# A change to a kernel

A Trainium2 kernel in raw Bass for eight cores. Each change is traced through the code before it is run; then its result is given, and at the end why.

## The inputs

From the reference program:

~~~python
D_MODEL = 1024
BATCH = 16
SEQ = 2048
DEPTH = 1
CHUNK = 64
Q_BLOCK = 128
NORM_EPS = 1e-6
NEG_INF = -1e30
DIFF_HEAD_DIM = 64
DIFF_HEADS = D_MODEL // (2 * DIFF_HEAD_DIM)
DIFF_V_DIM = 2 * DIFF_HEAD_DIM
DIFF_ROT_DIM = DIFF_HEAD_DIM // 4
ROPE_THETA = 500000.0
MLA_HEADS = 8
MLA_NOPE_DIM = 64
MLA_ROPE_DIM = 32
MLA_V_DIM = 64
MLA_Q_LORA = 3 * D_MODEL // 8
MLA_KV_LORA = D_MODEL // 4
MLA_ROPE_THETA = 10000.0
FFN_HIDDEN = ((8 * D_MODEL + 3 * 256 - 1) // (3 * 256)) * 256
PLE_DIM = 256
IN_SPLITS = (
    2 * DIFF_HEADS * DIFF_HEAD_DIM,
    2 * DIFF_HEADS * DIFF_HEAD_DIM,
    DIFF_HEADS * DIFF_V_DIM,
    MLA_Q_LORA,
    MLA_KV_LORA,
    MLA_ROPE_DIM,
    D_MODEL,
    D_MODEL,
)
IN_COLS = sum(IN_SPLITS)
IN_SPLIT_POINTS = [int(c) for c in np.cumsum(IN_SPLITS)[:-1]]
def setup_inputs(seed: int = 0) -> dict:
    key = jax.random.key(seed)
    ks = jax.random.split(key, 32)
    f32 = jnp.float32
    def nrm(k, shape, scale):
        return jax.random.normal(k, shape, f32) * scale
    def gain(k, shape):
        return 1.0 + 0.05 * jax.random.normal(k, shape, f32)
    L, D = DEPTH, D_MODEL
    return {
        "x": nrm(ks[0], (BATCH, SEQ, D), 1.0),
        "p": nrm(ks[1], (DEPTH, BATCH, SEQ, PLE_DIM), 1.0),
        "attn_norm": gain(ks[2], (L, D)),
        "w_in": nrm(ks[3], (L, D, IN_COLS), D ** -0.5),
        "b_gate": nrm(ks[4], (L, 2, D), 0.1),
        "lam_q1": nrm(ks[5], (L, DIFF_HEAD_DIM), 0.1),
        "lam_k1": nrm(ks[6], (L, DIFF_HEAD_DIM), 0.1),
        "lam_q2": nrm(ks[7], (L, DIFF_HEAD_DIM), 0.1),
        "lam_k2": nrm(ks[8], (L, DIFF_HEAD_DIM), 0.1),
        "diff_subln": gain(ks[9], (L, DIFF_V_DIM)),
        "w_o_diff": nrm(ks[10], (L, DIFF_HEADS * DIFF_V_DIM, D), (DIFF_HEADS * DIFF_V_DIM) ** -0.5),
        "q_norm": gain(ks[11], (L, MLA_Q_LORA)),
        "w_uq": nrm(ks[12], (L, MLA_Q_LORA, MLA_HEADS * (MLA_NOPE_DIM + MLA_ROPE_DIM)), MLA_Q_LORA ** -0.5),
        "kv_norm": gain(ks[13], (L, MLA_KV_LORA)),
        "w_ukv": nrm(ks[14], (L, MLA_KV_LORA, MLA_HEADS * (MLA_NOPE_DIM + MLA_V_DIM)), MLA_KV_LORA ** -0.5),
        "w_o_mla": nrm(ks[15], (L, MLA_HEADS * MLA_V_DIM, D), (MLA_HEADS * MLA_V_DIM) ** -0.5),
        "w_out": nrm(ks[16], (L, D, D), D ** -0.5),
        "ffn_norm": gain(ks[17], (L, D)),
        "w_ffn_gate": nrm(ks[18], (L, D, FFN_HIDDEN), D ** -0.5),
        "w_ffn_up": nrm(ks[19], (L, D, FFN_HIDDEN), D ** -0.5),
        "w_ffn_down": nrm(ks[20], (L, FFN_HIDDEN, D), FFN_HIDDEN ** -0.5),
        "ple_norm": gain(ks[21], (L, D)),
        "w_ple_gate": nrm(ks[22], (L, D, D), D ** -0.5),
        "b_ple_gate": nrm(ks[23], (L, D), 0.1),
        "w_ple": nrm(ks[24], (L, PLE_DIM, D), PLE_DIM ** -0.5),
        "final_norm": gain(ks[25], (D,)),
    }
~~~

## The kernel

This version passes the check below. Parts that the changes do not touch are left out, as marked.

~~~python
import math
from contextlib import ExitStack
import numpy as np
import ml_dtypes
import concourse.bass as bass
import concourse.mybir as mybir
from concourse.bass_utils import run_bass_kernel_spmd
F32 = mybir.dt.float32
BF16 = mybir.dt.bfloat16
AF = mybir.ActivationFunctionType
ALU = mybir.AluOpType
AX = mybir.AxisListType
NCORES = 8
SEQ_PER_CORE = 2
SQ = 2048
D = 1024
NT = 16
# ... lines 18 to 28 left out
SPANS = [(i,) for i in range(8)] + [(0, 1), (2, 3), (4, 5, 6)]
# ... lines 30 to 32 left out
class Banks:
    def __init__(self):
        self.n = [0] * len(SPANS)
        self.filled = [0] * len(SPANS)
        self.at = {}
        self.user = {}
    def begin(self, key, r, counted=True):
        before = sorted({self.user[b] for b in SPANS[r] if b in self.user})
        self.n[r] += 1
        self.filled[r] += counted
        self.at[key] = (r, self.filled[r], self.n[r])
        for b in SPANS[r]:
            self.user[b] = (r, self.n[r])
        return before
def build_program(nseq=SEQ_PER_CORE):
# ... lines 48 to 50 left out
    x_d = din("x", [nseq, SQ, D])
    p_d = din("p", [nseq, SQ, 256])
    y_d = nc.dram_tensor("y", [nseq, SQ, D], F32, kind="ExternalOutput").ap()
    w_in_d = din("w_in", [D, IN_COLS])
    w_od_d = din("w_o_diff", [1024, D])
# ... lines 56 to 58 left out
    w_om_d = din("w_o_mla", [512, D])
    w_out_d = din("w_out", [D, D])
    w_g_d = din("w_ffn_gate", [D, FF])
    w_u_d = din("w_ffn_up", [D, FF])
    w_d_d = din("w_ffn_down", [FF, D])
    w_pg_d = din("w_ple_gate", [D, D])
    w_pl_d = din("w_ple", [256, D])
    g_attn_d = din("attn_norm", [D])
    g_ffn_d = din("ffn_norm", [D])
    g_ple_d = din("ple_norm", [D])
    g_fin_d = din("final_norm", [D])
    b_ple_d = din("b_ple_gate", [D])
# ... lines 71 to 77 left out
    tab_d = din("rope_tabs", [4, 128, SQ])
# ... lines 79 to 81 left out
    G = ExitStack()
    with G:
        arena = G.enter_context(nc.sbuf_tensor("arena", [128, 207872 // 2], BF16))
        abase = nc.lookup_mloc(arena).addr
        def at(name, off, shape, dt):
            return nc.alloc_sbuf_tensor_at(name, list(shape), dt, offset=abase + off)
# ... lines 88 to 110 left out
        nstat = const("nstat", [128, 64], F32)
# ... lines 112 to 114 left out
        hT = at("hT", R0, [128, 8, SQ], BF16)
        odT = at("odT", R0 + 32768, [128, 8, SQ], BF16)
        latT = odT
        omT = at("omT", R0 + 65536, [128, 4, SQ], BF16)
        x1 = at("x1", R0, [128, NT, D], F32)
        Z = R0 + 81920
        gbcA = at("gbcA", Z, [128, D], F32)
        hnA = [at("hnA%d" % i, Z + 4096 + 2048 * i, [128, D], BF16) for i in range(2)]
        junkA = at("junkA", Z + 8192, [128, D], BF16)
        xsA = [at("xsA%d" % i, Z + 10240 + 4096 * i, [128, D], F32) for i in range(3)]
        z = Z
# ... lines 126 to 133 left out
        Ct = zat("Ct", [128, SQ], F32)
        St = zat("St", [128, SQ], F32)
        Vbuf = zat("Vbuf", [128, 8704], BF16)
        QT = [zat("QT%d" % i, [128, SQ], BF16) for i in range(2)]
        KT = [zat("KT%d" % i, [128, SQ], BF16) for i in range(2)]
# ... lines 139 to 143 left out
        odn = [zat("odn%d" % i, [128, 4, 128], BF16) for i in range(2)]
        omn = [zat("omn%d" % i, [128, 4, 64], BF16) for i in range(2)]
        rsq = zat("rsq", [128, 512], F32)
        rstd = zat("rstdl", [128, 512], F32)
        assert z <= 207872, z
        latf = [Vbuf[:, j * 1024:(j + 1) * 1024].bitcast(F32) for j in range(5)]
        sqs = [Vbuf[:, 5120 + j * 512:5120 + (j + 1) * 512] for j in range(5)]
        Vm = Vbuf[:, 0:16 * 8 * 66].rearrange("p (t h d) -> p t h d", t=16, h=8)
        Vd = Vbuf[:, 0:16 * 4 * 130].rearrange("p (t h d) -> p t h d", t=16, h=4)
# ... lines 153 to 160 stand in the diff
        hid = at("hid", R0 + 65536, [128, NF, 1024], BF16)
        sg = [at("sg%d" % i, Z + 32768 + 2048 * i, [128, 512], F32) for i in range(3)]
        g0 = R0 + 65536
        pT = at("pT", g0, [128, 2, SQ], BF16)
        pin = [at("pin%d" % i, g0 + 8192 + 1024 * i, [128, 256], F32) for i in range(2)]
        pbf = [at("pbf%d" % i, g0 + 10240 + 512 * i, [128, 256], BF16) for i in range(2)]
        bbc = at("bbc", g0 + 11264, [128, D], F32)
        gfb = at("gfb", g0 + 15360, [128, D], F32)
        gt = [[at("gt%d%d" % (k, i), g0 + 19456 + 2048 * (3 * i + k), [128, 512], F32) for k in range(3)]
              for i in range(2)]
        junkG = at("junkG", g0 + 31744, [128, D], BF16)
        ys = [at("ys%d" % i, g0 + 33792 + 4096 * i, [128, D], F32) for i in range(2)]
        gbcG = at("gbcG", g0 + 41984, [128, D], F32)
        hnG = [at("hnG%d" % i, Z + 32768 + 2048 * i, [128, D], BF16) for i in range(2)]
        junkN = at("junkN", Z + 36864, [128, D], BF16)
        gbc = {"A": gbcA, "E": gbcE, "G": gbcG}
        hns = {"A": hnA, "E": hnE, "G": hnG}
        junks = {"A": junkA, "E": junkE, "G": junkN}
        NORM = {"A": 0, "E": 1, "G": 2}
        psum = G.enter_context(nc.psum_tensor("ps", [128, 4096], F32))
        ptr_bf = psum[:, 3584:4096].bitcast(BF16)
        accd = psum[:, 2048:3584].rearrange("p (b n) -> p b n", b=3)[:, :, 0:387].rearrange("p b (k d) -> p b k d", k=3)
        def bk(b):
            return psum[:, b * 512:(b + 1) * 512]
# ... lines 185 to 188 left out
        def sem(name):
            return G.enter_context(nc.semaphore(name))
        full = [sem("full%d" % i) for i in range(11)]
        back = [sem("back%d" % i) for i in range(11)]
        wfull = [sem("wfull%d" % i) for i in range(3)]
        d_const = sem("d_const")
        d_gbc = sem("d_gbc")
        d_xsA = [sem("d_xsA%d" % i) for i in range(3)]
        d_xsD = [sem("d_xsD%d" % i) for i in range(2)]
# ... lines 198 to 208 left out
        n_rstd = sem("n_rstd")
        n_hn = sem("n_hn")
# ... lines 211 to 217 left out
        c_mg = sem("c_mg")
# ... lines 219 to 234 left out
        for s in range(nseq):
# ... lines 236 to 244 left out
            for nh in range(2):
                plan_load(("wo", s, nh), 1)
            for half in range(2):
                for fb in range(11):
                    plan_load(("gu", s, half, fb), 2)
                for nq in range(4):
                    plan_load(("dn", s, half, nq), 1)
            for nh in range(2):
                plan_load(("pg", s, nh), 1)
# ... lines 254 to 269 left out
        def w_gu(s, half, fb):
            return parts(("gu", s, half, fb), (8, 256), (8, 256))
# ... lines 272 to 335 left out
        def pe_prog(e):
            def use(key, b, counted=True):
                for r, n in B.begin(key, b, counted):
                    e.wait_ge(back[r], n)
# ... lines 340 to 342 left out
            def transposes(key, s, st, t):
                T = (s * 3 + NORM[st]) * NT + t
                use(key, TRP)
                e.wait_ge(n_hn, T + 1)
                src = hns[st][t % 2]
                for c in range(8):
                    i = e.transpose(out=ptr_bf[:, c * 128:(c + 1) * 128], in_=src[:, c * 128:(c + 1) * 128],
                                    identity=ident[:])
                i.then_inc(full[TRP], 1)
            def pe_norm(s, st):
                for t in range(NT):
                    transposes(("n" + st, s, t), s, st, t)
            def wait_tile(key):
                b, _, n = B.at[key]
                e.wait_ge(back[b], n)
# ... lines 358 to 427 left out
            def beside(s, kind, what):
# ... lines 429 to 431 left out
                elif what[0] == "mp":
                    _, h, tb = what
                    cs = slice(tb * 512, (tb + 1) * 512)
# ... lines 435 to 452 left out
                elif what[0] == "dp":
                    _, h, tb, n, part = what
                    cs = slice(tb * 512, (tb + 1) * 512)
# ... lines 456 to 461 left out
                    for c in range(4 * part, 4 * part + 4):
                        ins = e.matmul(bk(b), lhsT=wx[:, c, :], rhs=hT[:, c, cs], start=c == 0, stop=c == 7)
# ... lines 464 to 473 left out
            def pe_attn(s, g):
# ... lines 475 to 480 left out
                def score(k):
# ... lines 482 to 487 left out
                    for kt, q0, col in tiles:
                        for m in range(1 if kind == "m" else 2):
                            rows = slice(0, 96) if kind == "m" else slice(64 * m, 64 * m + 64)
# ... lines 491 to 497 left out
                        if diag and kind == "d":
                            for m in range(2):
                                ins = masked(pair(r)[:, 512 * m + col:512 * m + 512], slice(64 * m, 64 * m + 64), 0)
                    ins.then_inc(full[r], 1)
                def meet(k):
                    h, qt, first, last, tiles = st[k]
# ... lines 504 to 532 left out
            def pe_c(s):
                k = 0
                for j in range(8):
                    wga, wgb, wod, wom = w_c(s, j)
                    wait_w(("c", s, j))
                    for tb in range(NB):
                        cs = slice(tb * 512, (tb + 1) * 512)
# ... lines 540 to 542 left out
                        for n, (wx, src, nk) in enumerate(((wga, hT, 8), (wgb, hT, 8), (wod, odT, 8), (wom, omT, 4))):
                            if n == 2 and j == 0 and tb:
                                wait_tile(("fin", s, "d", 7, tb))
# ... lines 546 to 549 left out
                    w_last[("c", s, j)] = B.at[("c", s, j, 3, 3)][:2]
            def pe_d(s):
                wo = [parts(("wo", s, nh), (8, 512))[0] for nh in range(2)]
                wait_w(("wo", s, 0))
                wait_w(("wo", s, 1))
                for t in range(NT):
                    if t % 4 == 0:
                        e.wait_ge(c_mg, s * 32 + 28 + t // 4 + 1)
                    for nh in range(2):
# ... lines 559 to 564 stand in the diff
                k = 0
                for half in range(2):
                    for fb in range(11):
                        wg, wu = w_gu(s, half, fb)
                        wait_w(("gu", s, half, fb))
                        for fc in range(2):
                            for tbh in range(2):
                                tb = 2 * half + tbh
                                cs = slice(tb * 512, (tb + 1) * 512)
                                if fb == 0 and fc == 0:
                                    for t in range(4 * tb, 4 * tb + 4):
                                        wait_tile(("nE", s, t))
                                for n, wx in enumerate((wg, wu)):
                                    b = RING[k % 7]
                                    k += 1
# ... lines 580 to 585 stand in the diff
                        wait_w(("dn", s, half, nq))
                        for tl in range(8):
                            if nq == 0 and tl % 4 == 0:
                                wait_tile(("gu", s, half, 10, 1, tl // 4, 1))
                            b = RING[k % 7]
                            k += 1
                            use(("dn", s, half, nq, tl), b)
                            group(bk(b)[:, 0:256], [(hid[:, f, tl * 128:(tl + 1) * 128], wd[:, f, :]) for f in range(NF)],
                                  full[b])
                        w_last[("dn", s, half, nq)] = B.at[("dn", s, half, nq, 7)][:2]
            def pe_g(s):
                pe_norm(s, "G")
                for t in range(NT):
                    use(("pt", s, t), TRP)
                    e.wait_ge(p_bf, s * NT + t + 1)
                    for c in range(2):
                        ins = e.transpose(out=ptr_bf[:, c * 128:(c + 1) * 128], in_=pbf[t % 2][:, c * 128:(c + 1) * 128],
                                          identity=ident[:])
                    ins.then_inc(full[TRP], 1)
                wpg = [parts(("pg", s, nh), (8, 512))[0] for nh in range(2)]
# ... lines 606 to 610 left out
                for t in range(NT):
                    ts_ = slice(t * 128, (t + 1) * 128)
                    for nh in range(2):
                        ns = slice(nh * 512, (nh + 1) * 512)
                        b = RING[k % 7]
                        use(("pg", s, t, nh), b)
                        wait_tile(("pt", s, t))
                        group(bk(b), [(h2T[:, c, ts_], wpg[nh][:, c, :]) for c in range(8)], full[b])
                        b = RING[(k + 1) % 7]
                        k += 2
                        use(("pl", s, t, nh), b)
                        group(bk(b), [(pT[:, c, ts_], wpl[:, c, ns]) for c in range(2)], full[b])
                for nh in range(2):
                    w_last[("pg", s, nh)] = B.at[("pg", s, NT - 1, nh)][:2]
                w_last[("pl", s)] = B.at[("pl", s, NT - 1, 1)][:2]
            e.wait_ge(d_const, 160)
            e.wait_ge(c_dve, 2)
            for s in range(nseq):
                pe_norm(s, "A")
                pe_latents(s)
                pe_vm(s)
                pe_attn(s, 0)
                for g in range(2):
                    pe_vd(s, g)
# ... lines 635 to 641 stand in the diff
            own = 0
            def filled(key):
                b, n, _ = B.at[key]
                e.wait_ge(full[b], n)
                return b
# ... lines 647 to 654 stand in the diff
                            e.wait_ge(d_xsA[t % 3], xs_count(s, t))
                            src = xsA[t % 3][:]
                        else:
                            gone(("d", s, t, 1) if st == "E" else ("dn", s, 1, 3, 7))
                            src = x1[:, t, :]
                        if T >= 16:
                            e.wait_ge(n_hn, T - 15)
                        if T:
                            e.wait_ge(n_sq, T)
# ... lines 664 to 673 stand in the diff
                        b = filled(("lat", s, tb, j))
                        if j == 0 and s * NB + tb:
                            e.wait_ge(l_lat, (s * NB + tb) * 5)
                        e.activation(out=latf[j], in_=bk(b), func=AF.Copy)
                        e.activation(out=sqs[j], in_=bk(b), func=AF.Square).then_inc(back[b], 1)
                    for n, nrm in enumerate((384.0, 256.0)):
                        b = filled(("ssq", s, tb, n))
                        e.wait_ge(l_lat, (s * NB + tb) * 5 + (0, 3)[n])
                        e.activation(out=rsq[:], in_=bk(b), func=AF.Sqrt, scale=1.0 / nrm, bias=EPS).then_inc(back[b], 1)
            def act_vm(s):
                e.wait_ge(l_lat, (s + 1) * 20)
                for t in range(0, NT, 2):
                    b = filled(("vm", s, t))
                    e.activation(out=Vm[:, t, :, 0:64], in_=bk(b).rearrange("p (h d) -> p h d", h=8),
                                 func=AF.Copy).then_inc(back[b], 1)
            def act_attn(s, g):
                kind, _ = GROUPS[g]
                for k, (h, qt, _, _, tiles) in enumerate(ST[g], step0(s, g)):
                    r = filled(("sc", k))
# ... lines 693 to 700 left out
                    e.activation(out=p, in_=sc, func=AF.Exp, scale=SC_M if kind == "m" else SC_D).then_inc(back[r], 1)
            def act_vd(s, g):
                for t in range(0, NT, 2):
                    b = filled(("vd", s, g, t))
                    e.activation(out=Vd[:, t, :, 0:128], in_=bk(b).rearrange("p (h d) -> p h d", h=4),
                                 func=AF.Copy).then_inc(back[b], 1)
            def act_c(s):
                for j in range(8):
                    for tb in range(NB):
                        K = s * 32 + j * 4 + tb
                        if K >= 2:
                            e.wait_ge(c_mg, K - 1)
                        for n in range(2):
                            b = filled(("c", s, j, tb, n))
                            e.activation(out=mc[K % 2][n][:], in_=bk(b), func=AF.Sigmoid,
                                         bias=vecs[:, 8 * n + j:8 * n + j + 1]).then_inc(back[b], 1)
            def act_f(s):
                before = []
                for half in range(2):
                    for fb in range(11):
                        for fc in range(2):
                            for tbh in range(2):
                                b = filled(("gu", s, half, fb, fc, tbh, 0))
                                if len(before) >= 3:
# ... lines 725 to 730 stand in the diff
                    e.activation(out=pT[:, :, t * 128:(t + 1) * 128],
                                 in_=ptr_bf[:, 0:256].rearrange("p (c t) -> p c t", c=2),
                                 func=AF.Copy).then_inc(back[b], 1)
                for t in range(NT + 1):
                    if t < NT:
                        for nh in range(2):
                            n = (s * NT + t) * 2 + nh
                            gone(("pg", s, t, nh))
                            e.activation(out=gt[n % 2][1][:], in_=gt[n % 2][0][:], func=AF.Sigmoid).then_inc(g_sig, 1)
                    if t > 0:
                        T = s * NT + t - 1
                        e.wait_ge(g_x3, 2 * (T + 1))
                        if T >= 16:
                            e.wait_ge(q_y, T - 15)
                        if T:
                            e.wait_ge(q_sq, T)
                        c = 4 * (T % 16)
                        e.activation(out=junkG[:], in_=x1[:, t - 1, :], func=AF.Square,
                                     accum_out=stat[:, c:c + 1]).then_inc(q_sq, 1)
            e.wait_ge(c_lam, 1)
# ... lines 751 to 757 stand in the diff
                for g in range(2):
# ... lines 759 to 767 stand in the diff
            def filled(key):
                b, n, _ = B.at[key]
                e.wait_ge(full[b], n)
                return b
            def gone(key):
                b, _, n = B.at[key]
                e.wait_ge(back[b], n)
            def chain(ins):
                nonlocal own
# ... lines 777 to 798 stand in the diff
                    e.wait_ge(full[b], n)
                e.memset(wslot[loads[("lat", s)][0]][:, 5120:6144], 0.0).then_inc(z_kr, 1)
                e.wait_ge(d_tab, (4 * s + 2) * 16)
                for tb in range(NB):
                    cs = slice(tb * 512, (tb + 1) * 512)
                    b = filled(("lat", s, tb, 5))
                    e.tensor_tensor(out=ubf[tb % 2][:], in0=bk(b), in1=St[:, cs], op=ALU.mult)
                    e.tensor_tensor(out=rt1[tb % 2][:], in0=bk(b), in1=Ct[:, cs], op=ALU.mult).then_inc(back[b], 1)
                    b = filled(("krp", s, tb))
                    gone(("lat", s, tb, 5))
                    for i in range(2):
                        ins = e.tensor_tensor(out=KT[i][64:96, cs], in0=bk(b)[64:96, :], in1=rt1[tb % 2][64:96, :],
                                              op=ALU.add)
                    ins.then_inc(back[b], 1)
                    for n, (js, col) in enumerate((((0, 1, 2), 16), ((3, 4), 19))):
                        gone(("ssq", s, tb, n))
                        chain(e.reciprocal(out=rstd[:], in_=rsq[:]))
                        for i, j in enumerate(js):
                            e.scalar_tensor_tensor(out=latT[:, j, cs], in0=latf[j], scalar=vecs[:, col + i:col + i + 1],
                                                   in1=rstd[:], op0=ALU.mult, op1=ALU.mult).then_inc(l_lat, 1)
            def dve_vm(s):
                e.wait_ge(l_lat, (s + 1) * 20)
                e.memset(Vm[:, :, :, 64:65], 1.0).then_inc(v_one, 1)
                for t in range(1, NT, 2):
                    b = filled(("vm", s, t))
                    e.tensor_copy(out=Vm[:, t, :, 0:64],
                                  in_=bk(b).rearrange("p (h d) -> p h d", h=8)).then_inc(back[b], 1)
            nu = 0
            def finish(s, kind, h, qt):
                b = filled(("fin", s, kind, h, qt))
                src = bk(b).bitcast(BF16)
                qs = slice(qt * 512, (qt + 1) * 512)
                if kind == "m":
                    ro = 64 * (h % 2)
                    e.tensor_copy(out=omT[ro:ro + 64, h // 2, qs], in_=src[ro:ro + 64, 0:512]).then_inc(back[b], 1)
                else:
                    e.tensor_scalar(out=odT[:, h, qs], in0=src[:, 0:512], scalar1=vecs[:, 21:22], scalar2=None,
                                    op0=ALU.mult).then_inc(back[b], 1)
            def beside(s, kind, what):
                nonlocal nu
                if what[0] == "fin":
                    finish(s, kind, *what[1:])
                elif what[0] == "mp":
                    _, h, tb = what
                    cs = slice(tb * 512, (tb + 1) * 512)
                    b = filled(("kn", s, h, tb))
                    e.tensor_copy(out=KT[h % 2][0:64, cs], in_=bk(b)[0:64, :]).then_inc(back[b], 1)
                    b = filled(("uq", s, h, tb))
                    e.tensor_tensor(out=ubf[nu % 2][0:96, :], in0=bk(b)[0:96, :], in1=St[0:96, cs], op=ALU.mult)
                    e.tensor_tensor(out=rt1[nu % 2][0:96, :], in0=bk(b)[0:96, :], in1=Ct[0:96, cs],
                                    op=ALU.mult).then_inc(back[b], 1)
                elif what[0] == "mr":
                    _, h, tb = what
                    cs = slice(tb * 512, (tb + 1) * 512)
                    b = filled(("mr", s, h, tb))
                    gone(("uq", s, h, tb))
                    e.tensor_tensor(out=QT[h % 2][0:96, cs], in0=bk(b)[0:96, :], in1=rt1[nu % 2][0:96, :],
                                    op=ALU.add).then_inc(back[b], 1)
                    nu += 1
                elif what[0] == "dp":
                    _, h, tb, n, part = what
                    if part:
                        cs = slice(tb * 512, (tb + 1) * 512)
                        b = filled(("dp", s, h, tb, n))
                        if (h, tb, n) == (0, 0, 0):
                            e.wait_ge(d_tab, (4 * s + 4) * 16)
                        e.tensor_tensor(out=ubf[nu % 2][:], in0=bk(b), in1=St[:, cs], op=ALU.mult)
                        e.tensor_tensor(out=rt1[nu % 2][:], in0=bk(b), in1=Ct[:, cs], op=ALU.mult).then_inc(back[b], 1)
                else:
                    _, h, tb, n = what
                    cs = slice(tb * 512, (tb + 1) * 512)
                    b = filled(("dr", s, h, tb, n))
                    gone(("dp", s, h, tb, n))
                    e.tensor_tensor(out=(KT, QT)[n][h % 2][:, cs], in0=bk(b), in1=rt1[nu % 2][:],
                                    op=ALU.add).then_inc(back[b], 1)
                    nu += 1
            def dve_attn(s, g):
# ... lines 876 to 878 left out
                def block(k):
# ... lines 880 to 882 left out
                    if kind == "m":
# ... lines 884 to 886 left out
                        if n % 32 >= 2:
                            filled(("fin", s, "m", (n % 32 - 2) // 4, (n - 2) % 4))
                        e.tensor_tensor(out=omn[n % 2][:], in0=accm(a)[:, :, 0:64],
                                        in1=rc.unsqueeze(2).broadcast_to([128, 4, 64]),
                                        op=ALU.mult).then_inc(back[a], 1)
                    else:
                        e.reciprocal(out=rcs[:, 0:6].rearrange("p (b k) -> p b k", b=2), in_=accd[:, 0:2, :, 128])
                        chain(e.reciprocal(out=rcs[:, 6:8], in_=accd[:, 2, 0:2, 128]))
                        e.tensor_tensor(out=onm[:, 0:6, :].rearrange("p (b k) d -> p b k d", b=2),
                                        in0=accd[:, 0:2, :, 0:128],
                                        in1=rcs[:, 0:6].rearrange("p (b k) -> p b k", b=2).unsqueeze(3).broadcast_to(
                                            [128, 2, 3, 128]), op=ALU.mult)
                        e.tensor_tensor(out=onm[:, 6:8, :], in0=accd[:, 2, 0:2, 0:128],
                                        in1=rcs[:, 6:8].unsqueeze(2).broadcast_to([128, 2, 128]),
                                        op=ALU.mult).then_inc(back[AC], 1)
                def part(what, h, qt):
                    n = s * 32 + h * 4 + qt
                    c = 4 * (n % 4)
                    if what == "sum":
                        gone(("acc", s, "d", h, qt))
                        chain(e.scalar_tensor_tensor(out=odf[:], in0=onm[:, 4:8, :], scalar=neglam, in1=onm[:, 0:4, :],
                                                     op0=ALU.mult, op1=ALU.add))
                        chain(e.tensor_tensor(out=onm[:, 0:4, :], in0=odf[:], in1=odf[:], op=ALU.mult))
                        e.tensor_reduce(out=fstat[:, c:c + 4], in_=onm[:, 0:4, :], axis=AX.X, op=ALU.add).then_inc(f_var, 1)
                    else:
                        e.wait_ge(f_rs, n + 1)
                        if n % 32 >= 2:
                            filled(("fin", s, "d", (n % 32 - 2) // 4, (n - 2) % 4))
                        e.scalar_tensor_tensor(out=odn[n % 2][:], in0=odf[:], scalar=1.0 - LAM_INIT,
                                               in1=fstat[:, 32 + c:36 + c].unsqueeze(2).broadcast_to([128, 4, 128]),
                                               op0=ALU.mult, op1=ALU.mult).then_inc(f_out, 1)
# ... lines 918 to 927 left out
            def dve_vd(s, g):
                e.memset(Vd[:, :, :, 128:129], 1.0).then_inc(v_one, 1)
                for t in range(1, NT, 2):
                    b = filled(("vd", s, g, t))
                    e.tensor_copy(out=Vd[:, t, :, 0:128],
                                  in_=bk(b).rearrange("p (h d) -> p h d", h=4)).then_inc(back[b], 1)
# ... lines 934 to 936 left out
            def dve_c(s):
                for j in range(8):
                    for tb in range(NB):
# ... lines 940 to 942 left out
                            for h, qt in ORDER[2][1]:
                                finish(s, "d", h, qt)
                        for n, (gate, out) in enumerate(((sa, m1), (sb, m2))):
                            gone(("c", s, j, tb, n))
                            b = filled(("c", s, j, tb, 2 + n))
                            e.tensor_tensor(out=out[:], in0=bk(b), in1=gate[:], op=ALU.mult).then_inc(back[b], 1)
                        gone(("c", s, j, tb, 2))
                        gone(("c", s, j, tb, 3))
# ... lines 951 to 963 stand in the diff
                    for fb in range(11):
                        for fc in range(2):
                            for tbh in range(2):
                                gone(("gu", s, half, fb, fc, tbh, 0))
                                b = filled(("gu", s, half, fb, fc, tbh, 1))
# ... lines 969 to 974 stand in the diff
                            b = filled(("dn", s, half, nq, tl))
                            e.tensor_tensor(out=x1[:, t, nq * 256:(nq + 1) * 256], in0=bk(b)[:, 0:256],
                                            in1=x1[:, t, nq * 256:(nq + 1) * 256], op=ALU.add).then_inc(back[b], 1)
            def dve_g(s):
                for t in range(NT):
                    e.wait_ge(d_pin[t % 2], 16 * (8 * s + t // 2 + 1))
                    if t >= 2:
                        filled(("pt", s, t - 2))
                    e.tensor_copy(out=pbf[t % 2][:], in_=pin[t % 2][:]).then_inc(p_bf, 1)
                    if t % 2:
                        b = filled(("pt", s, t))
                        e.tensor_copy(out=pT[:, :, t * 128:(t + 1) * 128],
                                      in_=ptr_bf[:, 0:256].rearrange("p (c t) -> p c t", c=2)).then_inc(back[b], 1)
                e.wait_ge(d_bbc, 32 * (s + 1))
                for t in range(NT + 1):
                    if t < NT:
                        for nh in range(2):
                            n = (s * NT + t) * 2 + nh
                            ns = slice(nh * 512, (nh + 1) * 512)
                            g1, g2, g3 = gt[n % 2]
                            b = filled(("pg", s, t, nh))
                            if n >= 2:
                                e.wait_ge(g_sig, n - 1)
                            e.tensor_tensor(out=g1[:], in0=bk(b), in1=bbc[:, ns], op=ALU.add).then_inc(back[b], 1)
                            e.wait_ge(g_sig, n + 1)
                            b = filled(("pl", s, t, nh))
                            e.tensor_tensor(out=g3[:], in0=bk(b), in1=g2[:], op=ALU.mult).then_inc(back[b], 1)
                            gone(("pl", s, t, nh))
                            e.tensor_tensor(out=x1[:, t, ns], in0=x1[:, t, ns], in1=g3[:], op=ALU.add).then_inc(g_x3, 1)
                    if t > 0:
                        T = s * NT + t - 1
                        c = 4 * (T % 16)
                        e.wait_ge(q_rstd, T + 1)
                        if T >= 2:
                            e.wait_ge(d_y[T % 2], 16 * (T // 2))
                        e.scalar_tensor_tensor(out=ys[T % 2][:], in0=x1[:, t - 1, :], scalar=stat[:, c + 2:c + 3],
                                               in1=gfb[:], op0=ALU.mult, op1=ALU.mult).then_inc(q_y, 1)
# ... lines 1012 to 1014 left out
            e.tensor_tensor(out=lprod[:, 0, :], in0=lamt[:, 0, :], in1=lamt[:, 1, :], op=ALU.mult)
            chain(e.tensor_tensor(out=lprod[:, 1, :], in0=lamt[:, 2, :], in1=lamt[:, 3, :], op=ALU.mult))
            e.tensor_reduce(out=lsm[:, 0:2], in_=lprod[:], axis=AX.X, op=ALU.add).then_inc(c_lam, 1)
            e.wait_ge(as_, 1)
            chain(e.tensor_tensor(out=lsm[:, 4:5], in0=lsm[:, 3:4], in1=lsm[:, 2:3], op=ALU.subtract))
            chain(e.tensor_scalar(out=lsm[:, 5:6], in0=lsm[:, 4:5], scalar1=-LAM_INIT, scalar2=None, op0=ALU.add))
            for s in range(nseq):
                dve_norm(s, "A", hT)
                dve_latents(s)
                dve_vm(s)
                dve_attn(s, 0)
                for g in range(2):
                    dve_vd(s, g)
# ... lines 1028 to 1034 stand in the diff
        def pool_prog(e):
            own = 0
            def block_rstd(s, h):
                nonlocal own
                for n in range(s * 32 + h * 4, s * 32 + h * 4 + 4):
                    c = 4 * (n % 4)
                    e.wait_ge(f_var, n + 1)
                    e.tensor_scalar(out=fstat[:, 16 + c:20 + c], in0=fstat[:, c:c + 4], scalar1=1.0 / 128, scalar2=EPS,
                                    op0=ALU.mult, op1=ALU.add).then_inc(ps, 1)
# ... lines 1044 to 1047 left out
            def rstd_of(st, c, got, n, done):
                nonlocal own
                e.wait_ge(got, n)
                e.tensor_scalar(out=st[:, c + 1:c + 2], in0=st[:, c:c + 1], scalar1=1.0 / D, scalar2=EPS, op0=ALU.mult,
                                op1=ALU.add).then_inc(ps, 1)
# ... lines 1053 to 1056 left out
            def pool_norm(s, st):
                for t in range(NT):
                    T = (s * 3 + NORM[st]) * NT + t
                    rstd_of(nstat, 4 * (T % 16), n_sq, T + 1, n_rstd)
            def load(key, *pairs):
                slot, _, before = loads[key]
                if before is not None:
                    b, n = w_last[before]
# ... lines 1065 to 1073 left out
            for s in range(nseq):
                pool_norm(s, "A")
# ... lines 1076 to 1083 left out
                def load_c(j):
                    wga, wgb, wod, wom = w_c(s, j)
                    js = slice(j * 128, (j + 1) * 128)
# ... lines 1087 to 1103 left out
                for nh in range(2):
                    load(("wo", s, nh), (parts(("wo", s, nh), (8, 512))[0], wview(w_out_d)[:, :, nh * 512:(nh + 1) * 512]))
                pool_norm(s, "E")
                wdv = w_d_d.rearrange("(f p) n -> p f n", p=128)
                for half in range(2):
                    for fb in range(11):
                        wg, wu = w_gu(s, half, fb)
                        fs = slice(fb * 256, (fb + 1) * 256)
                        load(("gu", s, half, fb), (wg, wview(w_g_d)[:, :, fs]), (wu, wview(w_u_d)[:, :, fs]))
                    for nq in range(4):
                        load(("dn", s, half, nq),
                             (parts(("dn", s, half, nq), (NF, 256))[0], wdv[:, :, nq * 256:(nq + 1) * 256]))
                pool_norm(s, "G")
                for nh in range(2):
                    load(("pg", s, nh), (parts(("pg", s, nh), (8, 512))[0], wview(w_pg_d)[:, :, nh * 512:(nh + 1) * 512]))
                load(("pl", s), (parts(("pl", s), (2, 1024))[0], wview(w_pl_d)))
                for t in range(NT):
                    T = s * NT + t
                    rstd_of(stat, 4 * (T % 16), q_sq, T + 1, q_rstd)
        def sp_prog(e):
            def gone(key):
                b, _, n = B.at[key]
                e.wait_ge(back[b], n)
            def filled(key):
                b, n, _ = B.at[key]
                e.wait_ge(full[b], n)
            for out, src in ((ident, ident_d), (pdm, pd_d), (pmm, pm_d), (maskl, maskl_d), (maskr, maskr_d), (vecs, vecs_d)):
                e.dma_start(out=out[:], in_=src).then_inc(d_const, 16)
            for i in range(4):
                e.dma_start(out=lamt[:, i, :], in_=lam_d[i].partition_broadcast(128)).then_inc(d_const, 16)
            for s in range(nseq):
# ... lines 1135 to 1138 left out
                e.dma_start(out=gbcA[:], in_=g_attn_d.partition_broadcast(128)).then_inc(d_gbc, 16)
                for t in range(NT):
                    if t >= 3:
                        e.wait_ge(n_hn, s * 48 + t - 2)
                    e.dma_start(out=xsA[t % 3][:], in_=x_d[s, t * 128:(t + 1) * 128, :]).then_inc(d_xsA[t % 3], 16)
                filled(("nA", s, NT - 1))
                e.dma_start(out=Ct[:], in_=tab_d[0]).then_inc(d_tab, 16)
                e.dma_start(out=St[:], in_=tab_d[1]).then_inc(d_tab, 16)
# ... lines 1147 to 1159 stand in the diff
                e.dma_start(out=gfb[:], in_=g_fin_d.partition_broadcast(128)).then_inc(d_bbc, 16)
                for t in range(NT):
                    if t >= 2:
                        e.wait_ge(p_bf, s * NT + t - 1)
                    e.dma_start(out=pin[t % 2][:], in_=p_d[s, t * 128:(t + 1) * 128, :]).then_inc(d_pin[t % 2], 16)
                for t in range(NT):
                    T = s * NT + t
                    e.wait_ge(q_y, T + 1)
                    e.dma_start(out=y_d[s, t * 128:(t + 1) * 128, :], in_=ys[T % 2][:]).then_inc(d_y[T % 2], 16)
# ... lines 1169 to 1187 left out
def _rope_tables():
    pos = np.arange(SQ, dtype=np.float32)
    tabs = np.zeros((4, 128, SQ), np.float32)
# ... lines 1191 to 1194 left out
    c, sn = np.cos(ang).astype(np.float32).T, np.sin(ang).astype(np.float32).T
# ... lines 1196 to 1199 left out
    c, sn = np.cos(ang).astype(np.float32).T, np.sin(ang).astype(np.float32).T
# ... lines 1201 to 1227 left out
def kernel(x, p, attn_norm, w_in, b_gate, lam_q1, lam_k1, lam_q2, lam_k2, diff_subln, w_o_diff, q_norm, w_uq,
# ... lines 1229 to 1238 left out
    vecs[:, 0:8] = bg[0].reshape(8, 128).T
    vecs[:, 8:16] = bg[1].reshape(8, 128).T
    vecs[:, 16:19] = f(q_norm)[0].reshape(3, 128).T
    vecs[:, 19:21] = f(kv_norm)[0].reshape(2, 128).T
# ... lines 1243 to 1266 left out
~~~

## The check

Each version is built for the chip and then run in the instruction-level simulator with its race detector on. The run must end, and the outputs must be finite and agree with the reference within bounds. A version can fail by a data race, a semaphore race, a deadlock, NaN or inf, wrong values, a read of memory that it has not written, or a refusal by the build. The simulator fills memory that was never written with NaN and refuses most reads of bytes that still belong to an earlier tile.

## Change 1, to the kernel above

~~~diff
--- before.py
+++ after.py
@@ -153,8 +153,8 @@
         mgT = at("mgT", Z, [128, 8, SQ], BF16)
         mc = [[at("mc%d%d" % (k, i), Z + 32768 + 2048 * (4 * i + k), [128, 512], F32) for k in range(4)]
               for i in range(2)]
-        h2T = at("h2T", Z + 49152, [128, 8, SQ], BF16)
-        xsD = [at("xsD%d" % i, Z + 49152 + 4096 * i, [128, D], F32) for i in range(2)]
+        h2T = at("h2T", Z + 51200, [128, 8, SQ], BF16)
+        xsD = [at("xsD%d" % i, Z + 43008 + 4096 * i, [128, D], F32) for i in range(2)]
         gbcE = at("gbcE", Z + 32768, [128, D], F32)
         hnE = [at("hnE%d" % i, Z + 36864 + 2048 * i, [128, D], BF16) for i in range(2)]
         junkE = at("junkE", Z + 40960, [128, D], BF16)
@@ -559,6 +559,8 @@
                         b = RING[(2 * t + nh) % 7]
                         use(("d", s, t, nh), b)
                         group(bk(b), [(mgT[:, c, t * 128:(t + 1) * 128], wo[nh][:, c, :]) for c in range(8)], full[b])
+                    if t >= 2:
+                        transposes(("nE", s, t - 2), s, "E", t - 2)
                 for nh in range(2):
                     w_last[("wo", s, nh)] = B.at[("d", s, NT - 1, nh)][:2]
             def pe_f(s):
@@ -580,6 +582,9 @@
                                     use(("gu", s, half, fb, fc, tbh, n), b)
                                     group(bk(b), [(wx[:, c, fc * 128:(fc + 1) * 128], h2T[:, c, cs]) for c in range(8)],
                                           full[b])
+                                if (half, fb, fc, tbh) == (0, 0, 0, 1):
+                                    for t in (NT - 2, NT - 1):
+                                        transposes(("nE", s, t), s, "E", t)
                         w_last[("gu", s, half, fb)] = B.at[("gu", s, half, fb, 1, 1, 1)][:2]
                     for nq in range(4):
                         (wd,) = parts(("dn", s, half, nq), (NF, 256))
@@ -635,7 +640,6 @@
                     pe_attn(s, 1 + g)
                 pe_c(s)
                 pe_d(s)
-                pe_norm(s, "E")
                 pe_f(s)
                 pe_g(s)
         def act_prog(e):
@@ -647,8 +651,12 @@
             def gone(key):
                 b, _, n = B.at[key]
                 e.wait_ge(back[b], n)
-            def act_norm(s, st, dst):
-                for t in range(NT + 1):
+            def norm_out(st, s, t, dst):
+                b = filled(("n" + st, s, t))
+                e.activation(out=dst[:, :, t * 128:(t + 1) * 128], in_=ptr_bf.rearrange("p (c t) -> p c t", c=8),
+                             func=AF.Copy).then_inc(back[b], 1)
+            def act_norm(s, st, dst, lag, last):
+                for t in range(NT + lag):
                     if t < NT:
                         T = (s * 3 + NORM[st]) * NT + t
                         if st == "A":
@@ -664,10 +672,8 @@
                         c = 4 * (T % 16)
                         e.activation(out=junks[st][:], in_=src, func=AF.Square,
                                      accum_out=nstat[:, c:c + 1]).then_inc(n_sq, 1)
-                    if t % 2:
-                        b = filled(("n" + st, s, t - 1))
-                        e.activation(out=dst[:, :, (t - 1) * 128:t * 128],
-                                     in_=ptr_bf.rearrange("p (c t) -> p c t", c=8), func=AF.Copy).then_inc(back[b], 1)
+                    if t >= lag and (t - lag) % 2 == 0 and t - lag < last:
+                        norm_out(st, s, t - lag, dst)
             def act_latents(s):
                 for tb in range(NB):
                     for j in range(5):
@@ -725,6 +731,8 @@
                                     gone(before[-3])
                                 e.activation(out=sg[len(before) % 3][:], in_=bk(b), func=AF.Silu).then_inc(back[b], 1)
                                 before.append(("gu", s, half, fb, fc, tbh, 1))
+                                if len(before) == 2:
+                                    norm_out("E", s, NT - 2, h2T)
             def act_g(s):
                 for t in range(0, NT, 2):
                     b = filled(("pt", s, t))
@@ -751,7 +759,7 @@
             e.activation(out=lsm[:, 2:4], in_=lsm[:, 0:2], func=AF.Exp).then_inc(as_, 1)
             own += 1
             for s in range(nseq):
-                act_norm(s, "A", hT)
+                act_norm(s, "A", hT, 1, NT)
                 act_latents(s)
                 act_vm(s)
                 act_attn(s, 0)
@@ -759,9 +767,9 @@
                     act_vd(s, g)
                     act_attn(s, 1 + g)
                 act_c(s)
-                act_norm(s, "E", h2T)
+                act_norm(s, "E", h2T, 2, NT - 2)
                 act_f(s)
-                act_norm(s, "G", h2T)
+                act_norm(s, "G", h2T, 1, NT)
                 act_g(s)
         def dve_prog(e):
             own = 0
@@ -777,22 +785,26 @@
                 own += 1
                 ins.then_inc(vs, 1)
                 e.wait_ge(vs, own)
+            def normed(s, st, t):
+                T = (s * 3 + NORM[st]) * NT + t
+                c = 4 * (T % 16)
+                e.wait_ge(n_rstd, T + 1)
+                if t >= 2:
+                    filled(("n" + st, s, t - 2))
+                e.scalar_tensor_tensor(out=hns[st][t % 2][:], in0=xsA[t % 3][:] if st == "A" else x1[:, t, :],
+                                       scalar=nstat[:, c + 2:c + 3], in1=gbc[st][:], op0=ALU.mult,
+                                       op1=ALU.mult).then_inc(n_hn, 1)
+            def norm_out(st, s, t, dst):
+                b = filled(("n" + st, s, t))
+                e.tensor_copy(out=dst[:, :, t * 128:(t + 1) * 128],
+                              in_=ptr_bf.rearrange("p (c t) -> p c t", c=8)).then_inc(back[b], 1)
             def dve_norm(s, st, dst):
                 e.wait_ge(d_gbc, 16 * (3 * s + NORM[st] + 1))
                 for t in range(NT + 1):
                     if t < NT:
-                        T = (s * 3 + NORM[st]) * NT + t
-                        c = 4 * (T % 16)
-                        e.wait_ge(n_rstd, T + 1)
-                        if t >= 2:
-                            filled(("n" + st, s, t - 2))
-                        e.scalar_tensor_tensor(out=hns[st][t % 2][:], in0=xsA[t % 3][:] if st == "A" else x1[:, t, :],
-                                               scalar=nstat[:, c + 2:c + 3], in1=gbc[st][:], op0=ALU.mult,
-                                               op1=ALU.mult).then_inc(n_hn, 1)
+                        normed(s, st, t)
                     if t and t % 2 == 0:
-                        b = filled(("n" + st, s, t - 1))
-                        e.tensor_copy(out=dst[:, :, (t - 1) * 128:t * 128],
-                                      in_=ptr_bf.rearrange("p (c t) -> p c t", c=8)).then_inc(back[b], 1)
+                        norm_out(st, s, t - 1, dst)
             def dve_latents(s):
                 if s:
                     b, n = w_last[loads[("lat", s)][2]]
@@ -951,13 +963,21 @@
                         e.tensor_tensor(out=mgT[:, j, tb * 512:(tb + 1) * 512], in0=m1[:], in1=m2[:],
                                         op=ALU.add).then_inc(c_mg, 1)
             def dve_d(s):
-                for t in range(NT):
-                    e.wait_ge(d_xsD[t % 2], 16 * (8 * s + t // 2 + 1))
-                    for nh in range(2):
-                        ns = slice(nh * 512, (nh + 1) * 512)
-                        b = filled(("d", s, t, nh))
-                        e.tensor_tensor(out=x1[:, t, ns], in0=bk(b), in1=xsD[t % 2][:, ns],
-                                        op=ALU.add).then_inc(back[b], 1)
+                for t in range(NT + 1):
+                    if t < NT:
+                        e.wait_ge(d_xsD[t % 2], 16 * (8 * s + t // 2 + 1))
+                        for nh in range(2):
+                            ns = slice(nh * 512, (nh + 1) * 512)
+                            b = filled(("d", s, t, nh))
+                            e.tensor_tensor(out=x1[:, t, ns], in0=bk(b), in1=xsD[t % 2][:, ns],
+                                            op=ALU.add).then_inc(back[b], 1)
+                    if t:
+                        if t == 1:
+                            e.wait_ge(d_gbc, 16 * (3 * s + 2))
+                        gone(("d", s, t - 1, 1))
+                        normed(s, "E", t - 1)
+                    if t >= 2 and t % 2 and t < NT:
+                        norm_out("E", s, t - 2, h2T)
             def dve_f(s):
                 k = 0
                 for half in range(2):
@@ -969,6 +989,8 @@
                                 e.tensor_tensor(out=hid[:, 2 * fb + fc, tbh * 512:(tbh + 1) * 512], in0=bk(b),
                                                 in1=sg[k % 3][:], op=ALU.mult).then_inc(back[b], 1)
                                 k += 1
+                                if k == 2:
+                                    norm_out("E", s, NT - 1, h2T)
                     for nq in range(4):
                         for tl in range(8):
                             t = half * 8 + tl
@@ -1028,7 +1050,6 @@
                     dve_attn(s, 1 + g)
                 dve_c(s)
                 dve_d(s)
-                dve_norm(s, "E", h2T)
                 dve_f(s)
                 dve_norm(s, "G", h2T)
                 dve_g(s)
@@ -1147,13 +1168,12 @@
                 gone(("mr", s, 7, 3))
                 e.dma_start(out=Ct[:], in_=tab_d[2]).then_inc(d_tab, 16)
                 e.dma_start(out=St[:], in_=tab_d[3]).then_inc(d_tab, 16)
-                gone(("fin", s, "d", 7, 3))
+                e.wait_ge(c_mg, 32 * (s + 1))
+                e.dma_start(out=gbcE[:], in_=g_ffn_d.partition_broadcast(128)).then_inc(d_gbc, 16)
                 for t in range(NT):
                     if t >= 2:
                         gone(("d", s, t - 2, 1))
                     e.dma_start(out=xsD[t % 2][:], in_=x_d[s, t * 128:(t + 1) * 128, :]).then_inc(d_xsD[t % 2], 16)
-                e.wait_ge(c_mg, 32 * (s + 1))
-                e.dma_start(out=gbcE[:], in_=g_ffn_d.partition_broadcast(128)).then_inc(d_gbc, 16)
                 filled(("dn", s, 1, 3, 7))
                 e.dma_start(out=gbcG[:], in_=g_ple_d.partition_broadcast(128)).then_inc(d_gbc, 16)
                 e.dma_start(out=bbc[:], in_=b_ple_d.partition_broadcast(128)).then_inc(d_bbc, 16)
~~~

### Trace

1. Hunks in order.
 - Layout: `h2T` moves to Z+51200..83968 and `xsD` to Z+43008..51200.
 - `pe_d`: transposes of E tile t-2 follow the two groups of tile t (bank TRP, `n_hn`).
 - `pe_f`: transposes of tiles 14 and 15 come after gate/up (0,0,0,1).
 - `pe_norm(s, "E")` goes.
 - ACT: `norm_out` and `act_norm` gain a lag; E uses lag 2, last 14. `act_f` calls `norm_out` for tile 14 after two Silus.
 - DVE: `normed`, `norm_out`; `dve_d` interleaves `normed`; `dve_f` copies tile 15 at k == 2; `dve_norm(s, "E", h2T)` goes.
 - SP: the gbcE load and the `c_mg` wait now precede the xsD loads.

2. New xsD against the merge buffers. `mc[i][k]` lies at Z+32768+2048*(4*i+k), up to Z+49152, so xsD (from Z+43008) covers mc[1][1] to mc[1][3]. The last merge of sequence s is K = 32s+31. SP runs `e.wait_ge(c_mg, 32 * (s + 1))` before any xsD load, and `c_mg` rises with the add that reads m1 and m2. mc[1][1] is a gate, read by an earlier DVE product that the add waits for. The wait closes it.

3. junkE, Z+40960..43008, is mc[1][0]. Could ACT's first Square write it while the last gate is read? The Square waits `gone(("d", s, 0, 1))`. That add reads xsD, whose load follows `c_mg` 32(s+1). Closed. gbcE (Z+32768..36864) is loaded after the same wait, and hnE is written only after gbcE has landed.

4. New h2T starts where xsD ends, Z+51200, so tile 0 can be copied out while x tiles still arrive. The earlier overlap at Z+49152 is gone. It grows the end by 2048 bytes; R0 and some `zat` lines are left out, so the total cannot be formed.

5. Deadlock in the d phase. At t=2 PE issues d groups 2, then transposes(0), which needs `n_hn` for tile 0. DVE raises it in its iteration 1: `gone(d,0,1)`, then `normed(0)`, which needs ACT's Square 0 and Pool's rstd 0. DVE iteration 3 runs `normed(2)`, needing `filled(nE,0)`, issued by PE at t=2, then `norm_out(1)`, issued by PE at t=3 after d 3. For transposes(1), TRP must be freed by ACT's copy of tile 0 at ACT t=2, after Square 2, which needs only the d 2 adds. At t=15 PE issues d 15, then transposes(13); TRP needs tile 12's copy, at ACT t=14. DVE iteration 16 does `normed(15)` with `filled(nE,13)`. No circle.

6. Tail of copies. ACT's even tiles run t-lag = 0, 2, ..., 12 (14 is refused by `< last`), and DVE's odd ones run 1, ..., 13 (t=3..15). In `pe_f` tiles 14 and 15 follow gate/up (0,0,0,1): TRP for 14 needs DVE's copy of 13, and TRP for 15 needs ACT's copy of 14, which sits after the second Silu. The second Silu needs only the group already issued. DVE's copy of 15 follows two products. Gate/up in half 0 waits for tiles 0..7 and half 1 for 8..15, all registered by then. Counts agree.

7. The Silu buffers share bytes with the E-norm buffers: `sg[i]` is at Z+32768+2048*i. Thus sg[0] is gbcE's first half, sg[1] its second half, and sg[2] (Z+36864..38912) is exactly hnE[0]. Is sg[2] safe? The third Silu follows ACT's `norm_out("E", s, NT - 2, h2T)`, which waits until PE's transposes of tile 14, the last reader of hnE[0], are done. Safe. Tile 15's hnE[1] at Z+38912 is outside sg.

8. Are sg[0] and sg[1] safe, that is, is the last read of gbcE ordered before the first two Silus? The last reads are `in1=gbc[st][:]` in `normed(s, "E", 14)` and `normed(s, "E", 15)`, DVE iterations 15 and 16. The write is `e.activation(out=sg[len(before) % 3][:], in_=bk(b), func=AF.Silu)`. Its ACT predecessors are Square 15 and `b = filled(("gu", ..., 0))`; `gone(before[-3])` is skipped while fewer than three entries exist.

9. What does that full imply? PE issued the group after transposes(13), whose wait is `n_hn` for tile 13 only. For tb=0 it waits on copies of tiles 0..3. With k=0 it uses RING[0], last used by d index 28 (tile 14, nh 0); k=2, the second Silu's bank, is RING[2], d index 30 (tile 15, nh 0). Both frees come from DVE adds that stand before `normed(14)` in iteration 15. Nothing there covers `normed(14)` or `normed(15)`.

10. Indirect paths. The gate/up weights are loaded by Pool after `pool_norm(s, "E")`, so `wait_w` implies at most that rstd 15 was computed. That is what allows `normed(15)` to start, not what shows it has finished. The loads' slot waits come through `w_last`, a full count; for "wo" that is d(15, nh), again before `normed(14)`. The remaining load lines are left out. ACT's `n_hn` wait at T=31 of sequence 0 asks only for 16, met in the A norm. Pool's and SP's printed lines add no wait on the E tiles' `n_hn` here.

11. In the old order the edge existed: `pe_norm(s, "E")` made PE wait `n_hn` for all 16 tiles before the first gate/up group, so every gbcE read had finished before its full rose. With tiles 14 and 15 moved behind gate/up (0,0,0,1), that edge reaches only the third Silu. The Trainium skill's architecture overview says that engines run in parallel and are ordered only through semaphores, so ACT's write of Z+32768..36864 and DVE's read of those bytes are unordered.

12. Weighing. Placement, counts, and the TRP order hold up. The fault is the unordered pair sg[0]/sg[1] (ACT write) against gbcE (DVE read in `normed(15)`, and `normed(14)` by the same reasoning). The weight DMA latency may let DVE win in time, so the values may survive, but a detector judging by semaphore order should report it. The forecast is a data race in SBUF at the start of the FFN, with a reserve for an unseen line.

Verdict before the run: it fails with a data race (chance of passing: 12 in 100).

### Result

The version failed with a data race.

~~~text
RaceCondition: Single-core race (core 0)
WRITE(sg0_113) without proper synchronization with prior op READ(gbcE_108) which is DVE instruction #958, but this WRITE is only synchronized with DVE instructions through #955.
Prior Instruction I-33265 : DVE TensorScalarPtr out=[dt.bfloat16@hnE1_110_set:[[1024, 128], [1, 1024]]] in=[dt.float32@x1_64_set+15360:[[16384, 128], [1, 1024]], dt.float32@nstat_57_set+62:[[64, 128], [1, 1]], dt.float32@gbcE_108_set:[[1024, 128], [1, 1024]]] op0=AluOpType.mult reverse0=False op1=AluOpType.mult reverse1=False apply_transpose=False is_tensor_scalar_addr=False is_scalar_tensor_tensor=True is_tensor_tensor_scan=False negate_second_output=False  update:S[n_hn]++1
Current Instruction I-28362 : ACT Activation out=[dt.float32@sg0_113_set:[[512, 128], [1, 512]]] in=[dt.float32@ps_set:[[4096, 128], [1, 512]], 0, 1, 0] func=ActivationFunctionType.Silu  update:S[back0]++1
~~~

## Trying a fix

Steps 8 to 11 found this. DVE #958 is `normed(s, "E", 15)`: `hnE1`, `x1` at 15360 and `nstat` column 62 fit tile 15. `sg0` is ACT's first Silu output, ordered only through #955. ACT needs tile 15's `n_hn`, 48s+32, before either Silu.

~~~diff
--- before.py
+++ after.py
@@ -723,4 +723,5 @@
             def act_f(s):
                 before = []
+                e.wait_ge(n_hn, (s * 3 + NORM["E"] + 1) * NT)
                 for half in range(2):
                     for fb in range(11):
~~~

The wait puts both gbcE reads before every Silu. DVE reaches `normed(15)` without a gate/up result: it needs Square 15, Pool's rstd and transposes(13), all free of `act_f`. Thus no deadlock appears. The next `n_hn` increments follow G's Squares, so the count is ordered. No bytes move. The reserve is for another overlap of the moved `h2T` or `xsD` with buffers on left-out lines. Chance of passing: 88 in 100.

The patched version passed the check.

The pass confirms that ordering tile 15's `n_hn` before the Silus clears the reported race; the patched version was not run on a chip. It cures the fault: DVE raises `n_hn` in order, so the wait covers both late `gbcE` reads and both Silu writes. It gives up the overlap of the first Silus with `normed` of tiles 14 and 15. The same wait in `pe_f`, before the first gate/up group, would also do, but would hold PE too.

## Why change 1 failed

Before the change, `pe_norm(s, "E")` took in `n_hn` of all 16 tiles ahead of the first gate/up group, so the full behind each Silu also stood for finished reads of the gains. The rule is in the Trainium skill's overview: engines run in parallel and only semaphores order them. A chip could overwrite gains under the read of tile 15; whether timing lets it happen is not run.

The trace in hindsight. Steps 8 to 11 decided it, and they hold. Recounted, RING[0] and RING[2] match d indices 28 and 30, since (2t+nh) % 7 is 0 and 2, and `pe_f` starts with `k = 0`. Step 4 left the total unformed because lines are left out, and step 10 rested partly on unprinted load lines; the message settles that no wait there orders the read of tile 15. `sg[1]` and `normed(14)` are not named in the message, but the printed lines leave them unordered in the same way.

To carry over. When work is moved behind the first step of the next phase, list the buffers of that next phase that share bytes with buffers which the moved work, or the work that feeds it, still reads or writes, and check that the waits, together with program order on one engine, put the last such access before the first write.
